# A change to a kernel

A Trainium2 kernel in raw Bass. Each change is traced through the code before it is run; then its result is given, and at the end why.

## The inputs

From the reference program:

~~~python
D_MODEL = 1024
BATCH = 1
SEQ = 256
DEPTH = 1
GDN_HEADS = 8
GDN_DK = 128
GDN_DV = 128
GDN_CONV = 4
GDN_CHUNK = 64
NSA_HEADS = 8
NSA_GROUPS = 2
NSA_DH = 128
CMP_BLOCK = 32
CMP_STRIDE = 16
CMP_HIDDEN = 256
SEL_BLOCK = 64
SEL_TOPN = 16
WINDOW = 512
NSA_Q_BLOCK = 32
FORCE_BONUS = 1000.0
REL_BUCKETS = 32
REL_MAX_DIST = 1024
FFN_HIDDEN = ((8 * D_MODEL + 3 * 256 - 1) // (3 * 256)) * 256
NORM_EPS = 1e-6
GDN_QK_W = GDN_HEADS * GDN_DK
GDN_V_W = GDN_HEADS * GDN_DV
NSA_W = NSA_HEADS * NSA_DH
NSA_KV_W = NSA_GROUPS * NSA_DH
IN_SPLITS = (GDN_QK_W, GDN_QK_W, GDN_V_W, GDN_V_W, GDN_HEADS, GDN_HEADS,
             NSA_W, 6 * NSA_KV_W, 3 * NSA_HEADS, 2 * D_MODEL)
IN_WIDTH = sum(IN_SPLITS)
kernel_name = "hybrid_gdn_nsa_gated_merge_swiglu"
_drawn_inputs = setup_inputs
def setup_inputs(seed: int = 0) -> dict:
    key = jax.random.key(seed)
    ks = jax.random.split(key, 21)
    L = DEPTH
    f32 = jnp.float32
    def nrm(k, shape, scale):
        return jax.random.normal(k, shape, f32) * scale
    dt = jnp.exp(jax.random.uniform(ks[5], (L, GDN_HEADS), f32, math.log(1e-3), math.log(1e-1)))
    return {
        "x": nrm(ks[0], (BATCH, SEQ, D_MODEL), 1.0),
        "norm1_w": 1.0 + nrm(ks[1], (L, D_MODEL), 0.02),
        "w_in": nrm(ks[2], (L, D_MODEL, IN_WIDTH), D_MODEL ** -0.5),
        "conv_w": nrm(ks[3], (L, GDN_CONV, 2 * GDN_QK_W + GDN_V_W), GDN_CONV ** -0.5),
        "a_log": jnp.log(jax.random.uniform(ks[4], (L, GDN_HEADS), f32, 1.0, 16.0)),
        "dt_bias": dt + jnp.log(-jnp.expm1(-dt)),
        "gdn_norm_w": 1.0 + nrm(ks[6], (L, GDN_DV), 0.02),
        "cmp_pe": nrm(ks[7], (L, 2, CMP_BLOCK, NSA_DH), 0.02),
        "cmp_w1": nrm(ks[8], (L, 2, CMP_BLOCK * NSA_DH, CMP_HIDDEN), (CMP_BLOCK * NSA_DH) ** -0.5),
        "cmp_w2": nrm(ks[9], (L, 2, CMP_HIDDEN, NSA_DH), CMP_HIDDEN ** -0.5),
        "q_norm_w": 1.0 + nrm(ks[10], (L, NSA_DH), 0.02),
        "k_norm_w": 1.0 + nrm(ks[11], (L, 3, NSA_DH), 0.02),
        "rel_bias": nrm(ks[12], (REL_BUCKETS, NSA_HEADS), 0.5),
        "w_proj_a": nrm(ks[13], (L, GDN_V_W, D_MODEL), GDN_V_W ** -0.5),
        "w_proj_b": nrm(ks[14], (L, NSA_W, D_MODEL), NSA_W ** -0.5),
        "w_out": nrm(ks[15], (L, D_MODEL, D_MODEL), D_MODEL ** -0.5),
        "norm2_w": 1.0 + nrm(ks[16], (L, D_MODEL), 0.02),
        "w_gate": nrm(ks[17], (L, D_MODEL, FFN_HIDDEN), D_MODEL ** -0.5),
        "w_up": nrm(ks[18], (L, D_MODEL, FFN_HIDDEN), D_MODEL ** -0.5),
        "w_down": nrm(ks[19], (L, FFN_HIDDEN, D_MODEL), FFN_HIDDEN ** -0.5),
    }
def setup_inputs(seed=0):
    import zlib
    import numpy as np
    out = dict(_drawn_inputs(seed))
    spreads = {}
    factors = {'norm1_w': 4.28,
     'gdn_norm_w': 8.0,
     'cmp_pe': 43.521,
     'q_norm_w': 8.0,
     'k_norm_w': 8.0,
     'norm2_w': 13.517,
     'rel_bias': 4.98}
    for name, (base, spread) in spreads.items():
        noise = np.random.default_rng([zlib.crc32(name.encode()), seed]).standard_normal(out[name].shape)
        drawn = base * np.exp(spread * noise) if base else spread * noise
        out[name] = jnp.asarray(drawn.astype(out[name].dtype))
    for name, factor in factors.items():
        out[name] = (out[name] * factor).astype(out[name].dtype)
    return out
~~~

## The kernel

This version passes the check below. Parts that the changes do not touch are left out, as marked.

~~~python
import math
from contextlib import ExitStack
import concourse.bass as bass
import numpy as np
from concourse import mybir
D_MODEL, SEQ = 1024, 256
HEADS, DH = 8, 128
GROUPS = 2
CMP_BLOCK, CMP_STRIDE, CMP_HIDDEN = 32, 16, 256
NCMP = SEQ // CMP_STRIDE - CMP_BLOCK // CMP_STRIDE + 1
CONV = 4
REL_BUCKETS, REL_MAX_DIST = 32, 1024
FFN = ((8 * D_MODEL + 3 * 256 - 1) // (3 * 256)) * 256
EPS = 1e-6
P = 128
# ... lines 16 to 18 left out
LEVELS = int(math.log2(P))
NEG = -1e30
# ... lines 21 to 46 left out
CHUNKS = weight_chunks()
# ... lines 48 to 60 left out
    elif _k not in NO_BANK:
# ... lines 62 to 76 left out
SUB = 16
# ... lines 78 to 80 left out
for _l in range(FIRST_LEVEL, LEVELS):
    STAGES += [f"X{_l}"] + ([f"Y{_l}", f"T{_l}"] if _l < LEVELS - 1 else [f"Z{_l}"])
STAGES += ["w0", "s1", "v1", "o1", "ot"]
NB = 4
GRING = 3
RSQ_A, RSQ_B = 0.703952253, 2.38924456
RSQ_C = 1.0 / (RSQ_A * 3.0 / 8.0) ** 2
def stage_use(name, b):
    return NB * STAGES.index(name) + b
# ... lines 90 to 96 stand in the diff
    where = CHUNKS[n] + (half,) if n < len(CHUNKS) else None
    return [STAGE_AT[where]] if where in STAGE_AT else []
EARLY_SPLIT = {AT["cmpk", 0]: AT["nq", 0], AT["nq", 1]: AT["nq", 2], AT["nq", 3]: AT["ks", 0], AT["kw", 0]: AT["vs", 0],
# ... lines 100 to 118 left out
def slot_misc(n, half):
    return [m for m, where in MISC_SLOTS.items() if where == (n, half)]
MIX_TURNS = {AT["mgb", 2]: 0, AT["wo", 0]: 1}
def slot_units(n, half):
    i = 2 * n + half - FIRST_UNIT
# ... lines 124 to 130 stand in the diff
    with ctx:
        KB = 1024
        base = 16512
# ... lines 134 to 140 left out
        def own(name, shape, dt=f32):
            n = int(np.prod(shape[1:])) * (1 if dt == u8 else 4)
            return at(name, take(n), shape, dt)
# ... lines 144 to 153 left out
        sel4 = at("sel4", yb_at + 8 * KB, [P, 32])
# ... lines 155 to 162 left out
        kT, qT, vT, kn, ET, AXb, ATb, Db, DTb = (ar(i, n) for i, n in enumerate(
# ... lines 164 to 188 left out
        kc = at("kc", z_at + 2 * KB, [NCMP, GROUPS, DH])
# ... lines 190 to 194 left out
        bias_g = own("bias_g", [P, HEADS, SEQ])
# ... lines 196 to 203 left out
        cmp2 = at("cmp2", pt_at + 2 * KB, [P, 2, 2, DH])
# ... lines 205 to 209 left out
        wsm_hi = at("wsm_hi", pt_at, [P, KT, NSMALL], f32r)
        wsm_lo = at("wsm_lo", pt_at + 1280, [P, KT, NSMALL], f32r)
# ... lines 212 to 218 stand in the diff
        ones_sq = ar(8, "ones_sq", (P, P))
        cols_a = ar(8, "cols_a", (P, CONV * 24), off=512)
        levels = own("levels", [P, 2 * LEVELS, P], u8)
        onehot = at("onehot", sc_at + 2560, [REL_BUCKETS + 1, 384])
        relb = own("relb", [REL_BUCKETS + 1, HEADS])
        bias_v = at("bias_v", pt_at + 2560, [HEADS, 384])
        cols_b = own("cols_b", [P, NROWS])
        small = own("small", [P, TT, NSMALL])
        rowvalid = own("rowvalid", [P, 1])
# ... lines 228 to 230 left out
        col = {n: col_all[:, j] for j, n in enumerate(col_names)}
        two = lambda n: col_all[:, col_names.index(n):col_names.index(n) + 2].rearrange("p a h t -> p (a h t)")
        gates = own("gates", [P, TT, 3 * HEADS])
        ksum = own("ksum", [P, 8])
        kr = own("kr", [P, 8])
        wk = own("wk", [P, 3])
        zw = own("zw", [P, 1])
        warm = own("warm", [P, 1])
        scol = {n: own("s_" + n, [P, 8]) for n in ("c", "d", "x", "nm", "se", "fac")}
        xs = own("xs", [P, TT, 3])
        kcT = own("kcT", [P, GROUPS, 32])
# ... lines 242 to 248 stand in the diff
        raw_in = [sem(f"raw_in{i}") for i in range(NRAW + 1)]
        hi_done, lo_done = sem("hi_done"), sem("lo_done")
        first_hi, first_lo, second_lo = sem("first_hi"), sem("first_lo"), sem("second_lo")
# ... lines 252 to 257 stand in the diff
        vec_in, ident_in, const_in, levels_in, small_in, misc_in = sem("vec_in"), sem("ident_in"), sem("const_in"), sem("levels_in"), sem("small_in"), sem("misc_in")
        bias_out, bias_in = sem("bias_out"), sem("bias_in")
        csum_mm, csum_out, csum_tr = sem("csum_mm"), sem("csum_out"), sem("csum_tr")
# ... lines 261 to 263 left out
        pre_pe, pre_dve, pre_act = sem("pre_pe"), sem("pre_dve"), sem("pre_act")
        xss, xn_done = sem("xss"), sem("xn_done")
        tr_ready, h_hi_done, h_lo_done = sem("tr_ready"), sem("h_hi_done"), sem("h_lo_done")
        conv_acc, conv_done, conv_sq = (sem(n) for n in ("conv_acc", "conv_done", "conv_sq"))
        cols_ready, rk_ready, rq_ready, rn_ready = sem("cols_ready"), sem("rk_ready"), sem("rq_ready"), sem("rn_ready")
        g_mm = sem("g_mm")
        g_out = [sem(f"g_out{i}") for i in range(GRING)]
        et_ready, kf_ready, ss_ready, on_ready = (sem(n) for n in (
# ... lines 272 to 276 left out
        stage_cols, flat_zero = sem("stage_cols"), sem("flat_zero")
        fac_ready, vc_zero = sem("fac_ready"), sem("vc_zero")
        cmp2_in, et_scaled = sem("cmp2_in"), sem("et_scaled")
# ... lines 280 to 347 left out
        def wait_use(eng, name, b):
            u = stage_use(name, b)
            eng.wait_ge(g_out[u % GRING], u // GRING + 1)
# ... lines 351 to 357 left out
        def problems(t, b):
            return t[:, 4 * b:4 * b + 4, :]
# ... lines 360 to 364 left out
        def pcol(name, b):
            return col[name][:, 2 * b:2 * b + 2, :].rearrange("p h t -> p (h t)")
        def wide_col(name, b):
            return pcol(name, b).unsqueeze(2).to_broadcast([P, 4, P])
        block = ctx.enter_context(nc.Block())
        @block.sync
        def _(sp):
            for t in range(TT):
                sp.dma_start(x_sb[:, t, :], x[0, t * P:(t + 1) * P, :]).then_inc(x_tile[t], 16)
            sp.dma_start(ident[:], c_ident).then_inc(ident_in, 16)
            def load_chunk(n):
                m = RAW_BEFORE[n]
                if m is None and n in AHEAD:
                    sp.wait_ge(csum_mm, 2)
                if m is not None:
                    if m in SPLIT_NO:
                        sp.wait_ge(hi_done, SPLIT_NO[m] + 1)
                        wait_lo(sp, SPLIT_NO[m])
                    else:
                        sp.wait_ge(half_done, 2 * m + 2)
                for where, src in chunk_source(n):
                    r = raw[RAW_OF[n]]
                    dst = r[:, :, where] if where is not None else r[:].rearrange("p k c -> p (k c)").rearrange("p (k c) -> p k c", k=src.shape[1])
                    sp.dma_start(dst, src).then_inc(raw_in[RAW_OF[n]], 16)
            for k, landed in ((slice(0, KT // 2), raw_first), (slice(KT // 2, KT), raw_in[0])):
                sp.dma_start(raw[0][:, k, :], chunk_source(0)[0][1][:, k, :]).then_inc(landed, 16)
# ... lines 391 to 397 stand in the diff
            sp.dma_start(wsm[:, :, 2 * HEADS:], wi[:, :, NGATE:NGATE + 3 * HEADS]).then_inc(small_in, 16)
            for n in range(3, len(CHUNKS)):
                load_chunk(n)
            for i in range(4):
                sp.wait_ge(fin, i + 1)
                t, c = i // 2, i % 2
                sp.dma_start(out[0].rearrange("(t p) d -> p t d", p=P)[:, t, c * 512:(c + 1) * 512],
                             out_sb[:, t, c * 512:(c + 1) * 512]).then_inc(out_done, 16)
            sp.wait_ge(out_done, 64)
        @block.gpsimd
        def _(pool):
            nc.gpsimd.memset(ones[:], 1.0).then_inc(ones_set, 1)
            nc.gpsimd.memset(ones_sq[:], 1.0).then_inc(ones_set, 1)
# ... lines 411 to 415 left out
            pool.dma_start(onehot[:], c_onehot).then_inc(misc_in, 16)
            pool.dma_start(rowvalid[:], c_rowvalid).then_inc(misc_in, 16)
            pool.dma_start(par[:, 0, :], a_log[0:1, :].to_broadcast([P, HEADS])).then_inc(misc_in, 16)
            pool.dma_start(par[:, 1, :], dt_bias[0:1, :].to_broadcast([P, HEADS])).then_inc(misc_in, 16)
            nc.gpsimd.memset(flat[:], 0.0).then_inc(flat_zero, 1)
            pool.wait_ge(hi_done, 1)
            nc.gpsimd.tensor_tensor(w_lo[0][:, KT // 2:, :], raw[0][:, KT // 2:, :], w_hi[0][:, KT // 2:, :].bitcast(f32),
                                    ALU.subtract).then_inc(second_lo, 1)
            for k in range(8):
                pool.wait_ge(conv_done, k + 1)
                if k == 4:
                    pool.wait_ge(csum_mm, 1)
# ... lines 428 to 465 stand in the diff
            pool.wait_ge(solved, 1)
            pool.dma_start(sub_d, sub_t[:]).then_inc(sub_back, 16)
            pool.wait_ge(solved, 2)
            pool.dma_start(sub_dt, sub_tt[:]).then_inc(sub_back, 16)
            pool.wait_ge(sub_back, 32)
            pool.wait_ge(d_init, 2)
            for s in range(NSUB):
                pool.dma_start(rows(Db, s), cells(sub_d, s)).then_inc(diag_in, 16)
                pool.dma_start(rows(DTb, s), cells(sub_dt, s)).then_inc(diag_in, 16)
            pool.wait_ge(m_out, TURN_KW + 1)
            nc.gpsimd.memset(vcz[:], 0.0).then_inc(vc_zero, 1)
            def scale_o(b):
                pool.wait_ge(of_ready, 1)
                nc.gpsimd.tensor_tensor(problems(kT, b), problems(kT, b), wide_col("of", b), ALU.mult).then_inc(o_scaled, 1)
                pool.wait_ge(o_scaled, b + 1)
                pool.wait_ge(zs_done, 2 if b < NB // 2 else 4)
# ... lines 482 to 487 left out
        def _(act):
            count = [0]
            def link(ins):
                count[0] += 1
                ins.then_inc(act_step, 1)
                act.wait_ge(act_step, count[0])
# ... lines 494 to 513 left out
            nc.scalar.activation(xn_sb[:, 1, 512:], x_sb[:, 1, 512:], ACT.Copy, scale=scol["x"][:, 5:6]).then_inc(xn_done, 1)
            act.wait_ge(raw_first, 16)
            nc.scalar.activation(w_hi[0][:, 0:KT // 2, :], raw[0][:, 0:KT // 2, :], ACT.Copy).then_inc(first_hi, 1)
            for k in range(KT):
# ... lines 518 to 521 left out
                if k == 0:
                    act.wait_ge(pre_dve, 2)
                nc.scalar.activation(h_hi[:, k, :], ps[2 + k // 2][:, (k % 2) * SEQ:(k % 2 + 1) * SEQ], ACT.Copy,
                                     scale=cols_b[:, ROW_N1 + k:ROW_N1 + k + 1]).then_inc(h_hi_done, 1)
# ... lines 526 to 531 left out
            def small_gates():
                act.wait_ge(cols_ready, 1)
                link(nc.scalar.activation(col["t0"][:], col["t0"][:], ACT.Exp))
                act.wait_ge(misc_in, 80)
                nc.scalar.activation(par[:, 0, :], par[:, 0, :], ACT.Exp)
                nc.scalar.activation(col["t0"][:], col["t0"][:], ACT.Ln, bias=ones[:, 0:1]).then_inc(pre_act, 1)
            def decay_factors():
                act.wait_ge(cols_ready, 2)
                nc.scalar.activation(col["eg"][:], col["gc"][:], ACT.Exp)
# ... lines 541 to 546 stand in the diff
                    for half, (part, copied_one) in enumerate(((gsum, gside), (usum, uside))):
                        act.wait_ge(half_done, 2 * n + 1 + half)
                        if i >= 2:
# ... lines 550 to 566 left out
                if kind in ("gk", "gq", "gv"):
                    k = {"gk": 0, "gq": 4, "gv": 8}[kind] + i
                    if k >= 2:
                        act.wait_ge(conv_done, k - 1)
                    else:
                        act.wait_ge(pre_dve, 1)
# ... lines 573 to 575 left out
                    for a in range(2):
# ... lines 577 to 579 left out
                        ins = nc.scalar.activation(cacc[k % 2][:, a, :], part, ACT.Copy, scale=tap(k, a, CONV - 1))
# ... lines 581 to 597 left out
            def evacuate_wide(n, t):
                kind, i = CHUNKS[n]
                j = i - 1 + t
                if kind == "gz":
# ... lines 602 to 608 left out
                    nc.scalar.activation(gates_t[t][:].rearrange("p a c -> p (a c)"), stream_ps[(BANK_USE[n] + t) % 2][:],
                                         ACT.Tanh, scale=0.5).then_inc(zt, 1)
                if kind in ("mga", "mgb"):
# ... lines 612 to 616 left out
                    nc.scalar.activation(gates_t[t][:].rearrange("p a c -> p (a c)"), stream_ps[(BANK_USE[n] + t) % 2][:],
                                         ACT.Tanh, scale=0.5).then_inc(mg_done, 1)
            def split_mix(c):
                for b in (2 * c, 2 * c + 1):
                    act.wait_ge(mix_turned, b + 1)
                    nc.scalar.activation(mix_hi[:, 2 * b:2 * b + 2, :].rearrange("p k c -> p (k c)"), ps[2 + b][:], ACT.Copy, scale=0.5).then_inc(mix_hi_done, 1)
            def evacuate_late(n):
                kind, i = CHUNKS[n]
                if kind == "wo" and i >= 1:
# ... lines 626 to 630 left out
                    for t in range(TT):
                        act.wait_ge(x1_done, t + 1 if i == 1 else i + 1)
                        c = slice(0, 2 * CW) if i == 1 else slice(i * CW, (i + 1) * CW)
# ... lines 634 to 637 left out
                        act.wait_ge(half_done, 2 * AT["dn", (i - 4) // 2] + 1 + i % 2)
                    nc.scalar.activation(g_hi[i % 4][:], gu[i % 2][:], ACT.Copy).then_inc(g_hi_done, 1)
            def conv_step(k):
# ... lines 641 to 655 stand in the diff
                        nc.scalar.activation(problems(dst, b)[:, :, c], b4[:, :, c], ACT.Copy).then_inc(done, 1)
                    elif name == "w0":
                        act.wait_ge(g_mm, u + 1)
                        link(nc.scalar.activation(problems(AXb, b)[:, 0:4:2, :], b4[:, 0:2, :], ACT.Copy))
                        nc.scalar.activation(problems(Db, b)[:, 1:4:2, :], b4[:, 2:4, :], ACT.Copy, scale=-1.0).then_inc(done, 1)
                    elif name == "v1":
                        act.wait_ge(g_mm, u + 1)
                        link(nc.scalar.activation(problems(AXb, b)[:, 1:4:2, :], b4[:, 0:2, :], ACT.Copy))
                        for hh in range(2):
                            h = 2 * b + hh
                            ins = nc.scalar.activation(problems(Db, b)[:, 2 * hh + 1, :], b4[:, 2 + hh, :], ACT.Copy,
                                                       scale=col["gl"][:, h, 1:2])
                            if hh == 0:
                                link(ins)
                            else:
                                ins.then_inc(done, 1)
                    elif name == "o1":
                        act.wait_ge(done, u // GRING + 1)
                        nc.scalar.activation(problems(kn, b), problems(kT, b), ACT.Square).then_inc(ss_ready, 1)
            def misc(m):
                if m in (TURN_KS, TURN_KW):
# ... lines 677 to 679 left out
                    nc.scalar.activation(dst, log_ps[:].rearrange("p (t g c) -> p t g c", t=TT, g=GROUPS), ACT.Copy,
                                         scale=wk[:, 1 + j:2 + j]).then_inc(m_out, 1)
# ... lines 682 to 686 left out
                elif m == W2_V:
                    act.wait_ge(m_pe, m + 1)
                    act.wait_ge(vc_zero, 1)
                    for c in range(4):
                        rows = slice(32 * c, 32 * c + NCMP)
                        ins = nc.scalar.activation(vcz[rows, c, :], pv_ps[rows, DH:2 * DH], ACT.Copy)
# ... lines 693 to 705 left out
            def unit(i):
                if i < len(UNITS):
# ... lines 708 to 710 left out
                    for a in range(2):
                        nc.scalar.activation(sc[i % 3][:, a, 0:w], sc[i % 3][:, a, 0:w], ACT.Exp,
                                             bias=scol["nm"][:, 2 * (i % 3) + a:2 * (i % 3) + a + 1],
# ... lines 714 to 727 left out
            def second_norm(i):
                act.wait_ge(tr_ready, 4 + i + 1)
                for k in (2 * i, 2 * i + 1):
                    nc.scalar.activation(h_hi[:, k, :], ps[2 + k // 2][:, (k % 2) * SEQ:(k % 2 + 1) * SEQ], ACT.Copy,
                                         scale=cols_b[:, ROW_N2 + k:ROW_N2 + k + 1]).then_inc(h_hi_done, 1)
            for n in range(len(CHUNKS) + 1):
                kind, i = CHUNKS[n] if n < len(CHUNKS) else (None, 0)
                first_half_out = n < len(CHUNKS) and is_wide(n) and i % 2
                if n == 0:
                    act.wait_ge(raw_in[1], 16)
                    for k, done in ((slice(0, KT // 2), early_hi), (slice(KT // 2, KT), hi_done)):
                        nc.scalar.activation(w_hi[1][:, k, :], raw[1][:, k, :], ACT.Copy).then_inc(done, 1)
                else:
# ... lines 741 to 749 left out
                        evacuate(n - 1)
                    elif n in GU_OPENING:
# ... lines 752 to 759 stand in the diff
                    small_out()
                if n == 4:
                    small_gates()
# ... lines 763 to 770 stand in the diff
                    if half == 1 and n in MIX_TURNS:
                        split_mix(MIX_TURNS[n])
# ... lines 773 to 775 left out
                    if n - 1 in (AT["cmpk", 3], AT["cmpv", 3]) and half == 0:
# ... lines 777 to 780 left out
                    if (n, half) == (AT["ks", 0], 1):
                        act.wait_ge(csum_mm, 3)
# ... lines 783 to 787 left out
                    if (n, half) == SOFTMAX_C:
                        act.wait_ge(pc_s, 1)
                        nc.scalar.activation(pc[:], pc[:], ACT.Exp).then_inc(pc_e, 1)
                    for b in SPLIT_YA.get((n, half), []):
                        u = stage_use("ot", b)
                        act.wait_ge(g_mm, u + 1)
                        nc.scalar.activation(ya_hi[:, 2 * b:2 * b + 2, :].rearrange("p k c -> p (k c)"), gdn_ps[u % GRING][:], ACT.Copy,
                                             scale=zw[:]).then_inc(ya_hi_done, 1)
# ... lines 796 to 807 left out
        def _(dve):
            count = [0]
            def link(ins):
                count[0] += 1
                ins.then_inc(dve_step, 1)
                dve.wait_ge(dve_step, count[0])
# ... lines 814 to 861 left out
            nc.vector.tensor_tensor(w_lo[0][:, 0:KT // 2, :], raw[0][:, 0:KT // 2, :], w_hi[0][:, 0:KT // 2, :].bitcast(f32),
                                    ALU.subtract).then_inc(first_lo, 1)
            dve.wait_ge(pre_dve, 2)
            h_low(0, ROW_N1)
            dve.wait_ge(pre_pe, 3)
            nc.vector.tensor_copy(bias_v[:], ps[1][0:HEADS, 0:384]).then_inc(pre_dve, 1)
            for k, split, done in ((slice(0, KT // 2), early_hi, early_lo), (slice(KT // 2, KT), None, lo_done)):
# ... lines 869 to 872 left out
                nc.vector.tensor_tensor(w_lo[1][:, k, :], raw[1][:, k, :], w_hi[1][:, k, :].bitcast(f32), ALU.subtract).then_inc(done, 1)
# ... lines 874 to 876 left out
            def small_split():
                dve.wait_ge(pre_act, 1)
                nc.vector.tensor_tensor(wsm_lo[:], wsm[:], wsm_hi[:].bitcast(f32), ALU.subtract).then_inc(pre_dve, 1)
            def small_columns():
# ... lines 881 to 884 left out
                link(nc.vector.tensor_tensor(col["t1"][:], a, par[:, 1, :].unsqueeze(2).to_broadcast([P, HEADS, TT]), ALU.add))
                link(nc.vector.tensor_scalar(col["t2"][:], col["t1"][:], -1.0, None, ALU.mult))
                nc.vector.tensor_tensor(col["t0"][:], col["t1"][:], col["t2"][:], ALU.min).then_inc(cols_ready, 1)
                link(nc.vector.tensor_scalar(col["t1"][:], col["t1"][:], 0.0, None, ALU.max))
            def small_gates():
                dve.wait_ge(pre_act, 2)
                link(nc.vector.tensor_tensor(col["t1"][:], col["t1"][:], col["t0"][:], ALU.add))
# ... lines 892 to 897 stand in the diff
            def stage_columns():
                dve.wait_ge(pre_act, 3)
                link(nc.vector.tensor_scalar(col["beta"][:], col["beta"][:], 0.5, 0.5, ALU.mult, ALU.add))
                nc.vector.tensor_tensor(col["gl"][:, :, 1], col["eg"][:, :, 1], col["rq"][:, :, 1], ALU.mult).then_inc(stage_cols, 1)
                nc.vector.scalar_tensor_tensor(col["nbeta"][:], col["beta"][:], -1.0, col["rk"][:], ALU.mult, ALU.mult).then_inc(stage_cols, 1)
                nc.vector.tensor_tensor(col["kf"][:, :, 1], col["beta"][:, :, 1], col["eg"][:, :, 1], ALU.mult).then_inc(stage_cols, 1)
                link(nc.vector.tensor_scalar(gates[:], gates[:], 0.5, 0.5, ALU.mult, ALU.add))
            def conv(k):
                dve.wait_ge(copied, k + 1)
                step = [0, 0]
                for j in range(CONV - 1):
                    for a in range(2):
# ... lines 910 to 912 left out
                        ins = nc.vector.scalar_tensor_tensor(acc, src[:, a, j:j + SEQ], tap(k, a, j), acc, ALU.mult, ALU.add)
                        if (j, a) == (CONV - 2, 1):
                            ins.then_inc(conv_acc, 1)
                        else:
                            count[0] += 1
                            step[a] = count[0]
                            ins.then_inc(dve_step, 1)
            def of_heads(bank):
                return bank[:].rearrange("p (a t c x) -> p a t c x", a=2, t=TT, c=4)[:, :, :, :, 0]
            def by_chunk(name):
                return col[name][:].rearrange("p (c a) t -> p a t c", a=2)
            def gdn(name):
                for b in range(NB):
# ... lines 926 to 942 stand in the diff
                        nc.vector.tensor_tensor(problems(vT, b), b4, wide_col("beta", b), ALU.mult).then_inc(done, 1)
                    elif name == "gram":
                        dve.wait_ge(et_scaled, b + 1)
                        nc.vector.tensor_tensor(problems(ATb, b), b4, problems(ET, b), ALU.mult).then_inc(done, 1)
                    elif name == "kq":
                        nc.vector.tensor_tensor(problems(ET, b), b4, problems(ET, b), ALU.mult).then_inc(done, 1)
                    elif name[0] in "YZ":
# ... lines 950 to 954 left out
                        nc.vector.copy_predicated(problems(Db if name[0] == "Y" else DTb, b)[:, :, c], m, b4[:, :, c]).then_inc(done, 1)
                    elif name == "s1":
                        link(nc.vector.tensor_copy(problems(Db, b)[:, 0:4:2, :], b4[:, 0:2, :]))
                        nc.vector.tensor_tensor(problems(kT, b)[:, 0:4:2, :], b4[:, 2:4, :],
                                                pcol("rq", b)[:, 0:4:2].unsqueeze(2).to_broadcast([P, 2, P]), ALU.mult).then_inc(done, 1)
                    elif name == "o1":
                        for hh in range(2):
                            q = 2 * hh + 1
                            ins = nc.vector.scalar_tensor_tensor(problems(kT, b)[:, q, :], b4[:, hh, :], pcol("rq", b)[:, q:q + 1],
                                                                 problems(Db, b)[:, q, :], ALU.mult, ALU.add)
                        ins.then_inc(done, 1)
            def output_sums():
                for b in range(NB):
                    dve.wait_ge(ss_ready, b + 1)
                    ins = nc.vector.tensor_reduce(pcol("ss", b), problems(kn, b), AX.X, ALU.add)
# ... lines 970 to 974 left out
            def solve_diagonal(part):
# ... lines 976 to 987 left out
                for n in (4, 8)[part:part + 1]:
                    firsts = range(0, SUB, 2 * n)
                    low = lambda f: f * down + n * SUB
                    for left in (sub_m, sub_t):
                        for j, f in enumerate(firsts):
# ... lines 993 to 995 left out
                            ins = nc.vector.tensor_tensor(view(sub_x, j * n ** 3, (n * n, n), (n, n), (1, n)), view(left, lo, (r, n), (0, n), (c, n)),
                                                          view(sub_t, ro, (0, n), (1, n), (SUB, n)), ALU.mult)
                        link(ins)
                        for j, f in enumerate(firsts):
                            ins = nc.vector.tensor_reduce(view(sub_t, low(f), (SUB, n), (1, n)), view(sub_x, j * n ** 3, (n * n, n), (n, n), (1, n)),
# ... lines 1001 to 1053 left out
            def softmax_c():
# ... lines 1055 to 1061 left out
                    for t in range(TT):
                        ins = nc.vector.tensor_tensor(by_t[:, t], by_t[:, t], g0[:, t, :, :, 0], ALU.mult)
# ... lines 1064 to 1150 left out
            def evacuate_late(n):
                kind, i = CHUNKS[n]
                if kind == "gu":
                    dve.wait_ge(g_hi_done, i + 1)
                    nc.vector.tensor_tensor(g_lo[i % 4][:], gu[i % 2][:], g_hi[i % 4][:].bitcast(f32), ALU.subtract).then_inc(g_lo_done, 1)
            for n in range(len(CHUNKS) + 1):
                kind, _ = CHUNKS[n] if n < len(CHUNKS) else (None, 0)
                if n > 0:
# ... lines 1159 to 1176 left out
                    if n == AT["gu", 0]:
                        dve.wait_ge(xss, TT + 3 * TT)
                        link(nc.vector.tensor_reduce(scol["x"][:, 0:2], xs[:], AX.X, ALU.add))
                        link(radicand(scol["x"][:, 2:4], scol["x"][:, 0:2], 1.0 / D_MODEL, EPS))
                        rsqrt(scol["x"][:, 4:6], scol["x"][:, 2:4], scol["x"][:, 6:8], x1_rstd)
                    if CHUNKS[n - 1] not in LAST_OF_KIND:
                        evacuate_late(n - 1)
# ... lines 1184 to 1190 stand in the diff
                    small_split()
                if n == 4:
                    small_gates()
                if n == 6:
                    decay_factors()
                if n == 7:
                    dve.wait_ge(csum_tr, 1)
                    radicand(by_chunk("t1"), of_heads(ps[6]), 1.0, EPS).then_inc(rk_ready, 1)
                if n == 11:
                    dve.wait_ge(csum_tr, 2)
                    dve.wait_ge(rk_ready, 1)
                    link(radicand(by_chunk("t2"), of_heads(ps[6]), 1.0, EPS, DH ** -0.5))
                    rsqrt(two("rk"), two("t1"), two("rn"), rq_ready)
                    dve.wait_ge(rq_ready, 1)
                for half in range(2):
                    if half == 1 and n < len(CHUNKS) and is_wide(n) and CHUNKS[n][1] % 2:
                        evacuate_wide(n, 0)
                    if half == 1 and n in MIX_TURNS:
# ... lines 1209 to 1214 stand in the diff
                    for name in slot_stages(n, half):
                        gdn(name)
                    if (n, half) in SOLVES:
                        solve_diagonal(SOLVES[n, half])
                    if half == 1 and n - 1 in (AT["cmpk", 3], AT["cmpv", 3]):
                        hidden(0 if n - 1 == AT["cmpk", 3] else 1)
# ... lines 1221 to 1237 left out
                    for b in SPLIT_YA.get((n, half), []):
                        dve.wait_ge(ya_hi_done, b + 1)
                        nc.vector.scalar_tensor_tensor(ya_lo[:, 2 * b:2 * b + 2, :].rearrange("p k c -> p (k c)"), gdn_ps[stage_use("ot", b) % GRING][:], zw[:],
                                                       ya_hi[:, 2 * b:2 * b + 2, :].rearrange("p k c -> p (k c)").bitcast(f32),
                                                       ALU.mult, ALU.subtract).then_inc(ya_lo_done, 1)
# ... lines 1243 to 1261 left out
        def _(pe):
# ... lines 1263 to 1281 left out
            pe.wait_ge(ident_in, 16)
# ... lines 1283 to 1286 left out
            pe.matmul(ps[1][0:HEADS, 0:384], relb[:], onehot[:], start=True, stop=True).then_inc(pre_pe, 1)
# ... lines 1288 to 1290 left out
            def small_columns():
                pe.wait_ge(pre_act, 1)
                pe.wait_ge(pre_dve, 4)
                for k in range(KT):
                    last = three(((wsm_hi, wsm_lo), (h_hi, h_lo)), ps[7][0:NSMALL, 0:SEQ],
# ... lines 1296 to 1307 stand in the diff
                if n in SPLIT_NO:
                    s = SPLIT_NO[n]
# ... lines 1310 to 1388 left out
                else:
# ... lines 1390 to 1412 left out
                    if n == 1 and half == 0:
                        for k in range(KT):
                            if k == 0:
                                pe.wait_ge(pre_dve, 3)
# ... lines 1417 to 1429 left out
                                         k == 0, k == KT - 1)
                return last
# ... lines 1432 to 1437 stand in the diff
                        pe.wait_ge(conv_sq, 4 * (j + 1))
                    pe.wait_ge(ones_set, 2)
                    if j >= 1:
                        pe.wait_ge(csum_out, j)
                    squares, one = (nsq, ones_nq[:]) if j == 2 else (csq, ones_sq[:, 0:32])
                    for i in range(4):
                        last = pe.matmul(ps[5][32 * i:32 * i + 32, :], one, squares[i][:].rearrange("p a c -> p (a c)"), start=True, stop=True)
                    last.then_inc(csum_mm, 1)
                else:
                    pe.wait_ge(csum_out, j + 1)
                    if j == 1:
                        pe.wait_ge(rk_ready, 1)
# ... lines 1450 to 1456 stand in the diff
                        pe.wait_ge(g_out[u % GRING], u // GRING)
# ... lines 1458 to 1470 stand in the diff
                    elif name == "knT" or name[0] == "T":
                        if name[0] == "T":
                            src, before = Db, f"Y{name[1:]}"
                        else:
                            src, before = AXb, "kt"
# ... lines 1476 to 1478 left out
                    elif name in ("gram", "kq"):
                        wait_use(pe, "knT", b)
# ... lines 1481 to 1491 left out
                    elif name[0] in "YZ":
                        l = int(name[1:])
                        wait_use(pe, f"X{l}", b)
# ... lines 1495 to 1612 left out
            for n in range(len(CHUNKS)):
                kind, _ = CHUNKS[n]
                for half in range(2):
# ... lines 1616 to 1653 left out
                    for b in TURN_O.get((n, half), []):
                        turn_o(b)
def shape_constants():
# ... lines 1657 to 1663 stand in the diff
        m = (i[:, None] // (2 * s) == i[None, :] // (2 * s)) & (i[:, None] // s % 2 == 1) & (i[None, :] // s % 2 == 0)
        levels[:, l, :] = m
        levels[:, LEVELS + l, :] = m.T
    dist = SEQ - 1 - np.arange(384)
    d = np.maximum(dist, 0)
    exact = REL_BUCKETS // 2
    large = exact + (np.log(np.maximum(d, 1).astype(np.float32) / np.float32(exact)) / np.float32(math.log(REL_MAX_DIST / exact))
                     * np.float32(REL_BUCKETS - exact)).astype(np.int32)
    bucket = np.where(d < exact, d, np.minimum(large, REL_BUCKETS - 1))
    onehot = np.zeros((REL_BUCKETS + 1, 384), np.float32)
# ... lines 1674 to 1680 stand in the diff
    import concourse.bacc as bacc
    from concourse.bass_utils import run_bass_kernel_spmd
    nc = bacc.Bacc("TRN2", target_bir_lowering=False, num_devices=1)
    arrays = {n: np.ascontiguousarray(inputs[n]) for n in INS}
    arrays.update(shape_constants())
    args = [nc.dram_tensor("in_" + n, a.shape, mybir.dt.from_np(a.dtype), kind="ExternalInput").ap() for n, a in arrays.items()]
    scratch = nc.dram_tensor("bias_rows", [HEADS, 32, 384], mybir.dt.float32, kind="Internal").ap()
# ... lines 1688 to 1692 left out
~~~

## The check

Each version is built for the chip and then run in the instruction-level simulator with its race detector on. The run must end, and the outputs must be finite and agree with the reference within bounds. A version can fail by a data race, a semaphore race, a deadlock, NaN or inf, wrong values, a read of memory that it has not written, or a refusal by the build. The simulator fills memory that was never written with NaN and refuses most reads of bytes that still belong to an earlier tile. The race detector takes semaphore waits and drains, with what follows from them, as order. Queue order serves between TensorE's matmuls and transposes, except in the row-tile case below; on another engine it does not order a compute instruction's write after an earlier compute instruction's read, whatever the distance. It also counts as data races, when nothing orders them, two engines on one PSUM bank and 32-partition quadrant, reads included; two matmuls from different row tiles of one tiling mode into one bank and quadrant; and two Pool instructions in which different Q7 cores both read or both write the same 16 partitions, the cores being counted from each operand's start partition. A wait on an engine's compute instruction covers its earlier compute instructions. Most reads of SBUF or PSUM bytes last written under another tensor's name are refused, padding included.

## Change 1, to the kernel above

~~~diff
--- before.py
+++ after.py
@@ -90,7 +90,7 @@
 FIRST_STAGE_SLOT = AT["gv", 3] + 1
 UNITS = [(h, t) for h in range(HEADS) for t in range(TT)]
 FIRST_UNIT = 2 * AT["gz", 2] + 1
-STAGE_AT = {("kc", 0, 1): "row", ("vc", 0, 0): "kt", ("vc", 0, 1): "vt", ("cmpk", 0, 0): "knT", ("cmpk", 0, 1): "gram", ("cmpk", 1, 1): "kq",
+STAGE_AT = {("gv", 2, 1): "row", ("vc", 0, 0): "kt", ("vc", 0, 1): "vt", ("cmpk", 0, 0): "knT", ("cmpk", 0, 1): "gram", ("cmpk", 1, 1): "kq",
             ("cmpv", 0, 0): "X4", ("vs", 0, 0): "Y4", ("vs", 0, 1): "T4", ("cmpv", 1, 0): "X5", ("vw", 0, 0): "Y5", ("vw", 0, 1): "T5",
             ("cmpv", 2, 0): "X6", ("gz", 0, 0): "Z6", ("gz", 0, 1): "w0", ("cmpv", 3, 0): "s1", ("gz", 1, 0): "v1", ("gz", 1, 1): "o1"}
 def slot_stages(n, half):
@@ -124,7 +124,7 @@
     return [i] if 0 <= i < len(UNITS) + 3 else []
 def hybrid_block(nc, x, norm1_w, w_in, conv_w, a_log, dt_bias, gdn_norm_w, cmp_pe, cmp_w1, cmp_w2,
                  q_norm_w, k_norm_w, rel_bias, w_proj_a, w_proj_b, w_out, norm2_w, w_gate, w_up, w_down,
-                 c_ident, c_upper, c_negmask, c_levels, c_onehot, c_rowvalid, bias_rows, sub_a, sub_d, sub_dt, out):
+                 c_ident, c_upper, c_levels, c_onehot, c_rowvalid, bias_rows, sub_a, sub_d, sub_dt, out):
     f32, f32r, i32, u8 = mybir.dt.float32, mybir.dt.float32r, mybir.dt.int32, mybir.dt.uint8
     ALU, ACT, AX = mybir.AluOpType, mybir.ActivationFunctionType, mybir.AxisListType
     ctx = ExitStack()
@@ -212,7 +212,7 @@
         gate_t = own("gate_t", [P, 2, SEQ])
         gates_t = [gate_t, ar(2, "gate_u", (P, 2, SEQ), off=4 * KB)]
         csum_n = at("csum_n", cursor[0] - 2 * KB, [P, 2 * SEQ])
-        ident, upper, negmask = own("ident", [P, P]), own("upper", [P, P]), own("negmask", [P, P])
+        ident, upper, gc_rows = own("ident", [P, P]), own("upper", [P, P]), own("gc_rows", [P, P])
         vcz = at("vcz", yb_at + 12 * KB, [P, 4, DH])
         ones = own("ones", [P, 4])
         small_ch = ar(3, "small_ch", (NSMALL, SEQ))
@@ -242,7 +242,7 @@
         ps = [ctx.enter_context(nc.psum_tensor(f"ps{i}", [P, 512], f32)) for i in range(8)]
         stream_ps = ps[0:2]
         first_ps = [ps[0][:, 0:SEQ], ps[6][:, 0:SEQ]]
-        gdn_ps = ps[2:5]
+        gdn_ps, row_ps = ps[2:5], ps[2:6]
         log_ps, pt_ps, pv_ps = ps[5], ps[6], ps[7]
         def sem(name):
             return ctx.enter_context(nc.semaphore(name))
@@ -252,6 +252,7 @@
         early_hi, early_lo, cols_set = sem("early_hi"), sem("early_lo"), sem("cols_set")
         raw_first = sem("raw_first")
         rstd_ready = sem("rstd_ready")
+        rows_cum, sel_done, et_masked = sem("rows_cum"), sem("sel_done"), sem("et_masked")
         half_done = sem("half_done")
         copied = sem("copied")
         x_tile = [sem(f"x_tile{t}") for t in range(TT)]
@@ -391,7 +392,6 @@
             sp.wait_ge(vec_in, 112)
             load_chunk(1)
             sp.dma_start(upper[:], c_upper).then_inc(const_in, 16)
-            sp.dma_start(negmask[:], c_negmask).then_inc(const_in, 16)
             load_chunk(2)
             wi = w_in[0].rearrange("(k p) n -> p k n", p=P)
             sp.dma_start(wsm[:, :, 0:2 * HEADS], wi[:, :, GA:GA + 2 * HEADS]).then_inc(small_in, 16)
@@ -428,38 +428,39 @@
                 src = (kT if k < 4 else qT)[:, 4 * (k % 4):4 * (k % 4) + 4, :]
                 nc.gpsimd.tensor_tensor(csq[k % 4][:].rearrange("p a (t c) -> p (a t) c", t=TT), src, src, ALU.mult).then_inc(conv_sq, 1)
             pool.dma_start(levels[:], c_levels).then_inc(levels_in, 16)
-            pool.wait_ge(conv_done, 12)
-            pool.wait_ge(csum_mm, 2)
-            pool.wait_ge(ident_in, 16)
-            pool.wait_ge(pre_dve, 3)
-            pool.dma_start(bias_rows, bias_v[:].unsqueeze(1).to_broadcast([HEADS, 32, 384])).then_inc(bias_out, 16)
-            pool.wait_ge(stage_cols, 3)
+            pool.wait_ge(conv_acc, 12)
             for b in range(NB):
                 pool.wait_ge(et_ready, b + 1)
-                nc.gpsimd.tensor_tensor(problems(ET, b), problems(ET, b), wide_col("rk", b), ALU.mult).then_inc(et_scaled, 1)
+                nc.gpsimd.tensor_tensor(problems(ET, b), problems(ET, b), upper[:].unsqueeze(1).to_broadcast([P, 4, P]), ALU.mult).then_inc(et_masked, 1)
             pool.wait_ge(flat_zero, 1)
             pool.wait_ge(copied, COPY_NO[AT["kc", 0]] + 1)
             for r in range(2):
                 for g in range(GROUPS):
                     dst, src, e = window(0, r, g)
                     nc.gpsimd.tensor_tensor(dst, src, e, ALU.add).then_inc(flat_done, 1)
-            pool.wait_ge(bias_out, 16)
-            for a in range(4):
-                pool.dma_start(bias_g[32 * a:32 * a + 32, :, :],
-                               bass.AP(bias_rows.tensor, P - 1 - 32 * a, [[383, 32], [384 * 32, HEADS], [1, SEQ]])).then_inc(bias_in, 16)
+            pool.wait_ge(stage_cols, 3)
+            for b in range(NB):
+                pool.wait_ge(et_masked, b + 1)
+                nc.gpsimd.tensor_tensor(problems(ET, b), problems(ET, b), wide_col("rk", b), ALU.mult).then_inc(et_scaled, 1)
+            pool.wait_ge(pre_dve, 3)
+            pool.dma_start(bias_rows, bias_v[:].unsqueeze(1).to_broadcast([HEADS, 32, 384])).then_inc(bias_out, 16)
             pool.dma_start(cmp2[:], cmp_w2[0].rearrange("c (k p) d -> p c k d", p=P)).then_inc(cmp2_in, 16)
             nc.gpsimd.memset(DTb[:], 0.0).then_inc(d_init, 1)
-            for b in range(NB):
-                wait_use(pool, "kt", b)
-                nc.gpsimd.tensor_tensor(problems(kn, b), problems(kn, b), wide_col("kf", b), ALU.mult).then_inc(kf_ready, 1)
             rows = lambda t, s: t[s * SUB:(s + 1) * SUB, :, s * SUB:(s + 1) * SUB]
             cells = lambda d, s: bass.AP(d.tensor, s * 16 * SUB * SUB, [[SUB, SUB], [SUB * SUB, 16], [1, SUB]])
             for b in range(NB):
                 wait_use(pool, "gram", b)
             for s in range(NSUB):
                 pool.dma_start(cells(sub_a, s), rows(ATb, s)).then_inc(sub_out, 16)
+            for b in range(NB):
+                wait_use(pool, "kt", b)
+                nc.gpsimd.tensor_tensor(problems(kn, b), problems(kn, b), wide_col("kf", b), ALU.mult).then_inc(kf_ready, 1)
             pool.wait_ge(sub_out, 16 * NSUB)
             pool.dma_start(sub_m[:], sub_a).then_inc(sub_in, 16)
+            pool.wait_ge(bias_out, 16)
+            for a in range(4):
+                pool.dma_start(bias_g[32 * a:32 * a + 32, :, :],
+                               bass.AP(bias_rows.tensor, P - 1 - 32 * a, [[383, 32], [384 * 32, HEADS], [1, SEQ]])).then_inc(bias_in, 16)
             pool.wait_ge(hi_done, SPLIT_NO[AHEAD[-1]] + 1)
             wait_lo(pool, SPLIT_NO[AHEAD[-1]])
             nc.gpsimd.memset(Db[:], 0.0).then_inc(d_init, 1)
@@ -541,6 +542,10 @@
                 nc.scalar.activation(col["kf"][:], col["gl"][:], ACT.Exp)
                 nc.scalar.activation(col["beta"][:], small[:, :, HEADS:2 * HEADS].rearrange("p t h -> p h t"), ACT.Tanh, scale=0.5)
                 nc.scalar.activation(gates[:], small[:, :, 2 * HEADS:], ACT.Tanh, scale=0.5).then_inc(pre_act, 1)
+            def decays():
+                for b in range(NB):
+                    wait_use(act, "row", b)
+                    nc.scalar.activation(problems(ET, b), problems(ET, b), ACT.Exp, scale=-1.0).then_inc(et_ready, 1)
             def evacuate(n, steps="ab"):
                 kind, i = CHUNKS[n]
                 if kind == "gu" and "a" in steps:
@@ -641,15 +646,21 @@
                     act.wait_ge(conv_acc, k + 1)
                     dst = (kT, qT, vT)[k // 4][:, 4 * (k % 4):4 * (k % 4) + 4, :]
                     nc.scalar.activation(dst, cacc[k % 2][:].rearrange("p a (t c) -> p (a t) c", t=TT), ACT.Silu).then_inc(conv_done, 1)
+            def row_differences(b):
+                u = stage_use("row", b)
+                act.wait_ge(g_mm, u + 1)
+                rows4 = row_ps[b][:].rearrange("p (q c) -> p q c", q=4)
+                for q in range(4):
+                    ins = nc.scalar.activation(problems(ET, b)[:, q, :], rows4[:, q, :], ACT.Relu, scale=-1.0, bias=pcol("gc", b)[:, q:q + 1])
+                ins.then_inc(g_out[u % GRING], 1)
             def gdn(name):
+                if name == "row":
+                    return
                 for b in range(NB):
                     u = stage_use(name, b)
                     bank, done = gdn_ps[u % GRING], g_out[u % GRING]
                     b4 = bank[:].rearrange("p (q c) -> p q c", q=4)
-                    if name == "row":
-                        act.wait_ge(done, u // GRING + 1)
-                        nc.scalar.activation(problems(ET, b), problems(ET, b), ACT.Exp).then_inc(et_ready, 1)
-                    elif name == "knT" or name[0] in "XT":
+                    if name == "knT" or name[0] in "XT":
                         dst = {"k": ATb, "X": AXb, "T": DTb}[name[0]]
                         act.wait_ge(g_mm, u + 1)
                         c = level_columns(name)
@@ -752,8 +763,14 @@
                         evacuate(n - 1, "b")
                     if CHUNKS[n - 1] not in LAST_OF_KIND:
                         evacuate_late(n - 1)
-                for k in {FIRST_STAGE_SLOT: [n - 2, n - 1]}.get(n, [n - 2] if 2 <= n < FIRST_STAGE_SLOT else []):
-                    conv_step(k)
+                if 2 <= n <= FIRST_STAGE_SLOT:
+                    conv_step(n - 2)
+                for b in {FIRST_STAGE_SLOT - 1: (0, 1), FIRST_STAGE_SLOT: (2, 3)}.get(n, ()):
+                    row_differences(b)
+                if n == FIRST_STAGE_SLOT:
+                    decay_factors()
+                    decays()
+                    conv_step(n - 1)
                 if n == 2:
                     small_split()
                 if n == 3:
@@ -763,8 +780,6 @@
                 if n in (6, 10):
                     act.wait_ge(csum_mm, 1 if n == 6 else 2)
                     nc.scalar.activation(csum[:], ps[5][:], ACT.Copy).then_inc(csum_out, 1)
-                if n == FIRST_STAGE_SLOT:
-                    decay_factors()
                 for half in range(2):
                     if half == 1 and first_half_out:
                         evacuate_wide(n, 0)
@@ -892,6 +907,8 @@
                 nc.vector.scalar_tensor_tensor(col["g"][:], col["t1"][:], -1.0, par[:, 0, :].unsqueeze(2).to_broadcast([P, HEADS, TT]), ALU.mult, ALU.mult).then_inc(pre_dve, 1)
             def decay_factors():
                 dve.wait_ge(pre_pe, 5)
+                for b in range(NB):
+                    nc.vector.tensor_copy(gc_rows[32 * b:32 * b + 4, :], ps[7][32 * b:32 * b + 4, 0:P]).then_inc(rows_cum, 1)
                 link(nc.vector.tensor_copy(col["gc"][:].rearrange("p h t -> p (h t)"), ps[7][:, 384:400]))
                 nc.vector.tensor_tensor(col["gl"][:].rearrange("p h t -> p (h t)"), ps[7][:, 400:416],
                                         col["gc"][:].rearrange("p h t -> p (h t)"), ALU.subtract).then_inc(cols_ready, 1)
@@ -926,17 +943,10 @@
                     u = stage_use(name, b)
                     bank, done = gdn_ps[u % GRING], g_out[u % GRING]
                     b4 = bank[:].rearrange("p (q c) -> p q c", q=4)
-                    mine = name in ("row", "kt", "vt", "gram", "kq", "s1", "o1", "ot") or name[0] in "YZ"
+                    mine = name in ("kt", "vt", "gram", "kq", "s1", "o1", "ot") or name[0] in "YZ"
                     if mine:
                         dve.wait_ge(g_mm, u + 1)
-                    if name == "row":
-                        for q in range(4):
-                            ins = nc.vector.scalar_tensor_tensor(problems(ET, b)[:, q, :], b4[:, q, :], pcol("gc", b)[:, q:q + 1],
-                                                                 negmask[:], ALU.subtract, ALU.add)
-                        ins.then_inc(done, 1)
-                        if b == NB - 1:
-                            stage_columns()
-                    elif name == "kt":
+                    if name == "kt":
                         nc.vector.tensor_tensor(problems(kn, b), b4, wide_col("rk", b), ALU.mult)
                         nc.vector.tensor_tensor(problems(AXb, b), b4, wide_col("nbeta", b), ALU.mult).then_inc(done, 1)
                     elif name == "vt":
@@ -1184,7 +1194,7 @@
                 if n == 4:
                     small_columns()
                 if n == 5:
-                    link(nc.vector.tensor_reduce(sel4[:], ident[:].rearrange("p (a m) -> p m a", m=32), AX.X, ALU.add))
+                    nc.vector.tensor_reduce(sel4[:], ident[:].rearrange("p (a m) -> p m a", m=32), AX.X, ALU.add).then_inc(sel_done, 1)
                 if 1 <= n < FIRST_STAGE_SLOT:
                     conv(n - 1)
                 if n == 2:
@@ -1209,6 +1219,7 @@
                         split_mix(MIX_TURNS[n])
                     if (n, half) == (FIRST_STAGE_SLOT, 0):
                         conv(n - 1)
+                        stage_columns()
                     if half == 1 and n in LATE_IN_SLOT:
                         for m in slot_splits(n):
                             split_lo(m)
@@ -1296,12 +1307,14 @@
                                  lambda a: a[:, k, :], lambda a: a[:, k, :], k == 0, k == KT - 1)
                 last.then_inc(pre_pe, 1)
             def decay_columns():
-                pe.wait_ge(const_in, 32)
+                pe.wait_ge(const_in, 16)
                 pe.wait_ge(pre_dve, 5)
                 pe.wait_ge(ones_set, 2)
                 for t in range(TT):
                     pe.matmul(ps[7][:, 384 + t:400:2], upper[:], col["g"][:, :, t], start=True, stop=True)
-                    last = pe.matmul(ps[7][:, 400 + t:416:2], ones_sq[:], col["g"][:, :, t], start=True, stop=True)
+                    pe.matmul(ps[7][:, 400 + t:416:2], ones_sq[:], col["g"][:, :, t], start=True, stop=True)
+                for b in range(NB):
+                    last = pe.matmul(ps[7][32 * b:32 * b + 4, 0:P], pcol("g", b), upper[:], start=True, stop=True)
                 last.then_inc(pre_pe, 1)
             def half_chunk(n, half):
                 kind, i = CHUNKS[n]
@@ -1432,6 +1445,7 @@
             def head_sums(j, half):
                 if half == 0:
                     if j == 2:
+                        wait_use(pe, "row", NB - 1)
                         pe.wait_ge(nq_sq, 4)
                         pe.wait_ge(ones_set, 4)
                     else:
@@ -1450,7 +1464,20 @@
                     for i in range(4):
                         last = transpose((ps[7] if j == 2 else ps[6])[:, i * P:(i + 1) * P], (csum_n if j == 2 else csum)[:, i * P:(i + 1) * P])
                     last.then_inc(csum_tr, 1)
+            def decay_rows():
+                pe.wait_ge(rows_cum, NB)
+                pe.wait_ge(sel_done, 1)
+                for q in range(4):
+                    for b in range(NB):
+                        group = slice(32 * b, 32 * b + 4)
+                        last = pe.matmul(row_ps[b][:, q * P:(q + 1) * P], sel4[group, q:q + 1].to_broadcast([4, P]), gc_rows[group, :],
+                                         start=True, stop=True)
+                        if q == 3:
+                            last.then_inc(g_mm, 1)
             def gdn(name):
+                if name == "row":
+                    decay_rows()
+                    return
                 for b in range(NB):
                     u = stage_use(name, b)
                     if u >= GRING:
@@ -1458,13 +1485,7 @@
                     b4 = gdn_ps[u % GRING][:].rearrange("p (q c) -> p q c", q=4)
                     p4 = lambda t: problems(t, b)
                     mm = lambda q, lhsT, rhs, start=True, stop=True: pe.matmul(b4[:, q, :], lhsT, rhs, start=start, stop=stop)
-                    if name == "row":
-                        pe.wait_ge(pre_dve, 5)
-                        if b == 0:
-                            pe.wait_ge(rk_ready, 1)
-                        for q in range(4):
-                            last = mm(q, pcol("g", b)[:, q:q + 1].to_broadcast([P, P]), upper[:])
-                    elif name in ("kt", "vt"):
+                    if name in ("kt", "vt"):
                         pe.wait_ge(conv_done, b + 1 + (8 if name == "vt" else 0))
                         for q in range(4):
                             last = transpose(b4[:, q, :], p4(kT if name == "kt" else vT)[:, q, :])
@@ -1657,7 +1678,6 @@
     i = np.arange(P)
     ident = np.eye(P, dtype=np.float32)
     upper = (i[:, None] <= i[None, :]).astype(np.float32)
-    negmask = np.where(i[:, None] <= i[None, :], 0.0, NEG).astype(np.float32)
     levels = np.zeros((P, 2 * LEVELS, P), np.float32)
     for l in range(LEVELS):
         s = 1 << l
@@ -1674,7 +1694,7 @@
     onehot[bucket, np.arange(384)] = 1.0
     onehot[REL_BUCKETS, dist < 0] = NEG
     rowvalid = (i >= CMP_BLOCK - 1).astype(np.float32)[:, None]
-    return {"c_ident": ident, "c_upper": upper, "c_negmask": negmask, "c_levels": levels, "c_onehot": onehot, "c_rowvalid": rowvalid}
+    return {"c_ident": ident, "c_upper": upper, "c_levels": levels, "c_onehot": onehot, "c_rowvalid": rowvalid}
 INS = ["x", "norm1_w", "w_in", "conv_w", "a_log", "dt_bias", "gdn_norm_w", "cmp_pe", "cmp_w1", "cmp_w2", "q_norm_w", "k_norm_w",
        "rel_bias", "w_proj_a", "w_proj_b", "w_out", "norm2_w", "w_gate", "w_up", "w_down"]
 def kernel(**inputs):
~~~

### Trace

1. The hunks in order.
 - `STAGE_AT`: "row" moves from ("kc", 0, 1) to ("gv", 2, 1).
 - Signature: `c_negmask` goes.
 - `negmask` [P, P] becomes `gc_rows` [P, P], the same bytes.
 - `row_ps = ps[2:6]` is added, so row stages use PSUM banks 2 to 5.
 - Semaphores `rows_cum`, `sel_done`, `et_masked` are added.
 - SP: the negmask load goes, so `const_in` totals 16 for `upper`.
 - Pool: four waits go, a mask multiply by `upper` comes in, and the rk multiply, the bias DMAs, the `cmp2` load and the kf multiply are reordered.
 - ACT: `decays` and `row_differences` are added; the conv steps and `decay_factors` are re-placed.
 - DVE: four `gc_rows` copies are added, the row stage goes, `sel4` signals `sel_done`, `stage_columns` moves.
 - PE: `decay_columns` adds four matmuls into ps[7][32b:32b+4, 0:128]; `decay_rows` is added; `head_sums(2)` waits for row use.
 - Constants: negmask is dropped.

2. Is the new arithmetic right? `pcol("g", b)` is [P, 4] and `upper` is the rhs, so row q of ps[7][32b:32b+4] is the cumulative sum of problem q. `sel4[p, m]` is 1 where p % 32 == m, so lhsT `sel4[group, q:q+1]` broadcast to [4, P] picks row q of `gc_rows[group]` for all 128 output partitions. ACT forms relu(gc[i] - row[c]), then exp of its negative. Since g is not positive, gc falls, so for i <= c relu passes the value; for i > c it gives 0, exp gives 1, and `upper` turns that into 0. This equals the old masked exponential, and it is finite.

3. Do the row tiles collide in PSUM? Group b sits on partitions 32b to 32b+3 and writes only `row_ps[b]`, bank 2+b. For q = 0, b = 0..3 goes to banks 2, 3, 4, 5; for q = 3 the same. No two row tiles share a bank, so the PSUM rule about different row tiles is kept. Every matmul has start and stop, with nothing accumulating across them.

4. Are the ring counts right? Row uses are u = 0..3 and `g_mm` reaches 1, 2, 3, 4. ACT raises g_out[0], [1], [2], then [0] to 2. "kt" at b = 0 has u = 4, bank ps[3], and waits `g_out[1] >= 1`: row 1 has been read. u = 5 takes ps[4] with g_out[2] >= 1; u = 6 takes ps[2] with g_out[0] >= 2. Bank 5 is reused by `head_sums(2)`, which now has `wait_use(pe, "row", NB - 1)`, g_out[0] >= 2. Whether `head_sums(1, 1)` with its `csum_out` wait precedes `decay_rows` in the PE slot stands in unprinted lines.

5. Does ACT read `gc` before it is written? `rows_cum` is raised before the gc copy, so `rows_cum` alone does not cover gc. At n = 11, however, `conv_step(9)` first runs `act.wait_ge(conv_acc, k + 1)` = 10, from DVE's `conv(9)` in slot 10, four slots after `decay_factors` in slot 6. That later DVE instruction covers the copy.

6. Does Pool read `upper` after it lands? PE waits `const_in` 16, then pre_pe 5 leads to `rows_cum`, to `decay_rows`, to `g_mm`, to ACT and to `et_ready`. Pool waits `et_ready`, so the chain reaches the DMA. The ET multiply by rk waits `et_masked` b + 1 and `stage_cols` 3.

7. Does slot 12 hang? ACT: evacuate(11), conv_step(10), row differences 2 and 3, `decay_factors`, `decays`, then conv_step(11), which waits `conv_acc` 12. DVE reaches conv(11) after ACT's copy 12, then `stage_columns` waits pre_act 3, which ACT has already issued without conv 11. No cycle is visible there.

8. What did the removed Pool waits protect? They were `conv_done` 12, `csum_mm` 2, `ident_in` and the position of `pre_dve` 3. The `DTb` memset lies over `ones_sq` and `cols_a` (both `ar(8, ...)`, the slot whose tensor is DTb by the printed order as far as it shows). `conv_acc` 12 covers the tap readers, and `et_ready` follows ACT's own `csum_mm` 2 wait at n = 10. That part holds.

9. Now the moved `bias_out` wait. Formerly `pool.wait_ge(bias_out, 16)` stood before the four `bias_g` DMAs and thus also before the `cmp2` load. The new sequence is:
 `pool.wait_ge(pre_dve, 3)`
 `pool.dma_start(bias_rows, bias_v[:]...).then_inc(bias_out, 16)`
 `pool.dma_start(cmp2[:], cmp_w2[0]...).then_inc(cmp2_in, 16)`
 and `pool.wait_ge(bias_out, 16)` comes only after the `sub_m` load. Do the two DMAs touch the same bytes?
 - `bias_v = at("bias_v", pt_at + 2560, [HEADS, 384])`: 384 x 4 = 1536 bytes, pt_at + 2560 to pt_at + 4096, partitions 0 to 7.
 - `cmp2 = at("cmp2", pt_at + 2 * KB, [P, 2, 2, DH])`: 2 x 2 x 128 x 4 = 2048 bytes, pt_at + 2048 to pt_at + 4096, partitions 0 to 127.
 The overlap is all of `bias_v`.

10. Does anything order the read of `bias_v` before the write of `cmp2`? The two starts are adjacent on the Pool queue with no wait between. The DMA page of the Trainium skill says that nothing orders DMAs across the 16 engines and that the completion semaphore is the ordering a kernel author has; one queue is no substitute. Within one queue of one engine a later completion implies that earlier reads finished, but these transfers spread differently: the source of the first has 8 partitions, the destination of the second 128, so bytes of one partition need not pass through one engine. The first DMA also reads each row 32 times, so it is still reading when the next is issued. `cmp2` data could reach the bias rows, and the detector has no semaphore edge to take as order.

11. Other places. kf now follows the `gram` wait; the printed gram consumers need `et_scaled`, issued earlier, and the PE lines naming `kf_ready` are left out. `bias_g` waits `bias_out` 16 and arrives later; its consumers' lines are not printed. `cmp2` also overlaps `wsm_lo`, whose readers finished before pre_pe 5, upstream of `et_ready`.

12. Weighing: the decay rework closes on its counts. The lost edge between the `bias_v` read and the `cmp2` write is present on every schedule, since no instruction lies between the two starts. A data race report is forecast at that pair; wrong bias values would be a consequence of it rather than the first failure.

Verdict before the run: it fails with a data race (chance of passing: 5 in 100).

### Result

The version failed with a data race.

~~~text
RaceCondition: Single-core race (core 0)
WRITE(cmp2_136) without proper synchronization with prior op READ(bias_v_158) that updates bias_out to 16, but this WRITE only waited on bias_out >= 0. Both are SDMA packets (numbered per (queue, engine) ring, over the whole run, in the order their producers registered them): prior is packets on SWDGE queue 0 (qPoolDynamic) engines 0,1,2,3,4,5,6,7 (#6 on engine 0); current is packets on SWDGE queue 0 (qPoolDynamic) engines 0,1,2,3,4,5,6,7,8,9,10,11,12,13,14,15 (#7 on engine 0): the two DMAs spray these bytes over their engines differently (or the simulator does not know which engine moves whic [cut]
Prior Instruction I-526 :  PL DMACopy wait:S[pre_dve]>=3 out=[dt.float32@bias_rows_set:[[384, 256], [1, 1], [1, 384]]] in=[dt.float32@bias_v_158_set:[[384, 8], [0, 32], [1, 384]]] queue=qPoolDynamic mode=Copy oob_is_err=True cce_op=AluOpType.bypass single_packet=False ant_dge_precooked=False  update:S[bias_out]+=16
Current Instruction I-527 :  PL DMACopy out=[dt.float32@cmp2_136_set:[[512, 128], [128, 4], [1, 128]]] in=[dt.float32@in_cmp_w2_set:[[128, 128], [16384, 4], [1, 128]]] queue=qPoolDynamic mode=Copy oob_is_err=True cce_op=AluOpType.bypass single_packet=False ant_dge_precooked=False  update:S[cmp2_in]+=16
~~~

## Trying a fix

Steps 9 and 10 found this fault. I-526 reads bias_v_158 and raises bias_out to 16; I-527 writes cmp2_136 with only bias_out >= 0, over engines 0 to 15 against 0 to 7. The wait has to precede the cmp2 load; the message is cut after that comparison.

~~~diff
--- before.py
+++ after.py
@@ -445,4 +445,5 @@
             pool.wait_ge(pre_dve, 3)
             pool.dma_start(bias_rows, bias_v[:].unsqueeze(1).to_broadcast([HEADS, 32, 384])).then_inc(bias_out, 16)
+            pool.wait_ge(bias_out, 16)
             pool.dma_start(cmp2[:], cmp_w2[0].rearrange("c (k p) d -> p c k d", p=P)).then_inc(cmp2_in, 16)
             nc.gpsimd.memset(DTb[:], 0.0).then_inc(d_init, 1)
@@ -458,5 +459,4 @@
             pool.wait_ge(sub_out, 16 * NSUB)
             pool.dma_start(sub_m[:], sub_a).then_inc(sub_in, 16)
-            pool.wait_ge(bias_out, 16)
             for a in range(4):
                 pool.dma_start(bias_g[32 * a:32 * a + 32, :, :],
~~~

The full count 16 shows that the bias rows have been read and written, so the cmp2 write is ordered after the read, and the later bias_g loads stay covered on the same queue. No count or space changes, and the awaited DMA depends on nothing later, so no cycle arises. The remaining risk is a second fault that the first hid, likely around the moved kf multiply, whose PE readers are left out; a pass is likelier. Chance of passing: 83 in 100.

The patched version passed the check.

The run confirms that the patch cures the fault in the simulator; the patched version was not run on a chip. The wait for 16 is needed, but its place gives up the change's deferral of that wait: the `cmp2` load, the `DTb` memset and the Pool work behind them now wait for the bias rows. The suspected second fault in the moved kf loop did not show; no run tested that hunk alone.

## Why change 1 failed

The deciding rule comes from the DMA page of the Trainium skill: nothing orders DMAs across engines, and the completion semaphore gives the order. In the passing kernel `pool.wait_ge(bias_out, 16)` protected `bias_v`, because it stood above both the `bias_g` DMAs and the `cmp2` load. A chip could be harmed: weights of `cmp2` could reach `bias_rows` and so the bias; this was not run.

The trace in hindsight. Steps 9 and 10 decided it and hold on the overlap and on the missing wait. Step 10 goes too far in one clause: the 32 reads of each row make it possible, not certain, that the first DMA "is still reading when the next is issued".

Step 1 is loose in one count: of the Pool waits above the ET loop, `conv_done` 12, `csum_mm` 2 and `ident_in` 16 go, while `pre_dve` 3 and `stage_cols` 3 only move down.

Step 8 rests on the printed unpacking, where `DTb` is the ninth name and so slot 8 if the cut `enumerate(` counts from 0. Steps 4 and 11 leave open the PE slot order and the users of `kf_ready` and `bias_g`. The patched version keeps the decay rework and the place of the kf loop behind the `gram` wait, so its pass settles those doubts for the simulator only.

To carry over. When a wait on a DMA's completion is moved down a queue, check each instruction that now starts above it: does it write bytes of the earlier DMA's source, or read or write bytes of its destination? Add up the aliased offsets. With no wait between, the common queue orders a later DMA's write after an earlier DMA's read only where one engine's ring carries both, and it orders neither a later DMA's read nor a later DMA's write after an earlier DMA's write.
